# A change to a kernel

A Trainium2 kernel in raw Bass. Each change is traced through the code before it is run; then its result is given, and at the end why.

## The inputs

From the reference program:

~~~python
D_MODEL = 1024
BATCH = 1
SEQ = 256
DEPTH = 1
DEC_BATCH = 8
DEC_SEQ = 4
PAST_LEN = 2048
PAGE_SIZE = 128
N_META = 16
RW_WIDTH = D_MODEL // 2
RW_HEAD_DIM = 64
RW_HEADS = RW_WIDTH // RW_HEAD_DIM
RW_DECAY_LORA = 64
RW_AAA_LORA = 64
RW_GATE_LORA = 128
RW_GN_EPS = RW_HEAD_DIM * 1e-5
GDN_WIDTH = D_MODEL // 2
GDN_HEAD_DIM = 128
GDN_HEADS = GDN_WIDTH // GDN_HEAD_DIM
GDN_CONV = 4
GDN_CHUNK = 64
GDN_CONV_CH = 3 * GDN_WIDTH
N_GROUPS = 4
EXPERTS_PER_GROUP = 8
N_EXPERTS = N_GROUPS * EXPERTS_PER_GROUP
EXPERT_FF = 512
TOP_K_IN_GROUP = 2
RMS_EPS = 1e-6
RW_SIZES = (RW_WIDTH, RW_WIDTH, RW_WIDTH, RW_DECAY_LORA, RW_AAA_LORA, RW_GATE_LORA)
RW_COLS = sum(RW_SIZES)
GDN_COLS = 4 * GDN_WIDTH + 2 * GDN_HEADS
IN_COLS = RW_COLS + GDN_COLS + 2 * D_MODEL
kernel_name = 'hybrid_rwkv7_gdn_hmoe_step'
~~~

The reference program's inputs, by name, type and shape:

~~~text
x_prompt: float32 [1, 256, 1024]
x_sample: float32 [8, 4, 1024]
state_shift: float32 [1, 8, 1024]
state_wkv: float32 [1, 8, 8, 64, 64]
state_conv: float32 [1, 8, 3, 1536]
state_gdn: float32 [1, 8, 4, 128, 128]
meta_tokens: float32 [16, 1024]
norm1_w: float32 [1, 1024]
w_in: float32 [1, 1024, 5896]
mu_shift: float32 [1, 1792]
rw_w0: float32 [1, 512]
rw_w2: float32 [1, 64, 512]
rw_a0: float32 [1, 512]
rw_a2: float32 [1, 64, 512]
rw_g2: float32 [1, 128, 512]
rw_k_k: float32 [1, 512]
rw_k_a: float32 [1, 512]
rw_r_k: float32 [1, 8, 64]
rw_lnx_w: float32 [1, 512]
rw_lnx_b: float32 [1, 512]
gdn_conv_w: float32 [1, 4, 1536]
gdn_A_log: float32 [1, 4]
gdn_dt_bias: float32 [1, 4]
gdn_norm_w: float32 [1, 128]
w_oA: float32 [1, 512, 1024]
w_oB: float32 [1, 512, 1024]
w_o: float32 [1, 1024, 1024]
norm2_w: float32 [1, 1024]
router_g: float32 [1, 1024, 4]
router_g_b: float32 [1, 4]
router_e: float32 [1, 1024, 32]
router_e_b: float32 [1, 32]
moe_w_gate: float32 [1, 32, 1024, 512]
moe_w_up: float32 [1, 32, 1024, 512]
moe_w_down: float32 [1, 32, 512, 1024]
norm_f_w: float32 [1024]
~~~

## The kernel

This version passes the check below. Parts that the changes do not touch are left out, as marked.

~~~python
from contextlib import ExitStack
import numpy as np
import concourse.bass as bass
from concourse import mybir
F32 = mybir.dt.float32
I32 = mybir.dt.int32
ACT = mybir.ActivationFunctionType
ALU = mybir.AluOpType
AX = mybir.AxisListType
P = 128
D = 1024
KD = D // P
NSEQ, TSEQ, META, SEQ = 8, 4, 16, 256
C = 64
COL_META, COL_S, COL_P = 16, 32, 64
N = COL_P + SEQ
NC = N // C
M = N - COL_S
RW_T, QKV_T, Z_T = 14, 12, 4
IN_T = RW_T + QKV_T + Z_T
HR, HG = 8, 4
T4 = 4
# ... lines 23 to 28 stand in the diff
CONVN = XC - 3
class Cols:
    def __init__(self):
        self.at, self.width = {}, 0
    def add(self, name, n):
# ... lines 34 to 36 left out
for _name, _n in (("ident", P), ("ones", P), ("blockones", P), ("center", P), ("sum_r", T4 * 8),
                  ("spread_r", T4 * P), ("sum_g", 8 * 8), ("spread_g", 8 * P), ("gmask0", P),
                  ("gmask1", P), ("incl", N), ("strict", N), ("low", LEVELS * C), ("up", LEVELS * C),
# ... lines 40 to 42 left out
PAR = Cols()
# ... lines 44 to 48 left out
def constants():
# ... lines 50 to 63 left out
    spread = np.broadcast_to((h[:, None, None] == h[None, :, None]), (8, 8, P))
    put("spread_g", spread)
    put("spread_g", spread, 32)
    seq = np.full(C, -1)
# ... lines 68 to 81 left out
    put("seq", np.tile(seq[:, None] == np.arange(NSEQ + 1)[None], (2, 1)))
# ... lines 83 to 94 left out
def build(nc, dram):
    ctx = ExitStack()
    with ctx:
# ... lines 98 to 103 left out
        def K(name):
            return cst[:, CST.at[name][0]:CST.at[name][1]]
        def W(name):
            return par[:, PAR.at[name][0]:PAR.at[name][1]]
        def spread(ap, n):
            return ap.unsqueeze(len(ap.shape)).to_broadcast([*ap.shape, n])
# ... lines 110 to 130 left out
            def take(self, *shape):
                v = at(self.pos, *shape)
                self.pos += int(np.prod(shape))
                return v
# ... lines 135 to 139 left out
        xc = [r.take(XC) for _ in range(2)]
        conv_acc = [r.take(CONVN) for _ in range(2)]
# ... lines 142 to 149 left out
        AR = r.take(T4, NC, 2, C)
# ... lines 151 to 153 left out
        SV = r.take(NC, HR * C)
        BKt = r.take(NC, T4, P)
        PTs = r.take(T4, NC + NSEQ)
# ... lines 157 to 164 left out
        SVm = [r.take(HR * C) for _ in range(2)]
        STr = r.take(T4, P)
# ... lines 167 to 172 left out
        SW = at(proj_at, NSEQ, T4, P)
        assert NSEQ * T4 * P <= RW_T * N
        r = Region(work_at)
        KQ = r.take(HG, NC, 2, C)
        qdec = r.take(HG, N)
        eGb = r.take(HG, N)
# ... lines 179 to 181 left out
        QKD = r.take(NC, HG, C)
        sqg = at(r.pos, 8, N)
        kdec = r.take(NC, HG, P)
        bV = r.take(NC, HG, P)
# ... lines 186 to 192 stand in the diff
        rows = r.take(N)
        srow = r.take(N)
        cols = r.take(NC, P)
# ... lines 196 to 199 left out
        wg_ring = [r.take(2, KD, P) for _ in range(2)]
        wo_ring = [r.take(2, T4, P) for _ in range(2)]
        wf_ring = [r.take(KD, P) for _ in range(2)]
# ... lines 203 to 244 left out
        bank = [ctx.enter_context(nc.psum_tensor(f"bank{i}", [P, 512], F32)) for i in range(8)]
        def bk(i, *shape):
            v = bank[i][:, 0:int(np.prod(shape))]
            if len(shape) > 1:
                names = "abcde"[:len(shape)]
                v = v.rearrange(f"p ({' '.join(names)}) -> p {' '.join(names)}", **dict(zip(names, shape)))
            return v
        S = {n: sem(n) for n in (
            "rms_sq", "rms_mm", "rms_root", "head_sq", "head_sum", "head_root", "head_inv", "head_spread",
            "ld_cst", "ld_par", "ld_x", "xn", "x_packed",
            "ld_w0", "ld_w1", "proj_done", "psum_free", "ab_done",
            "shift_step", "zc_done", "lora_in", "lora_mm", "lora_out", "cum", "exps",
            "bonus_in", "bonus_mm", "bk_done", "gram_r",
# ... lines 258 to 286 left out
        before = {}
# ... lines 288 to 307 left out
            def step(ins):
                count[0] += 1
                ins.then_inc(S[name], 1)
                eng.wait_ge(S[name], count[0])
            return step
        halves = [(0, slice(0, C)), (1, slice(C, P))]
        n_stores = 7
        @block.sync
        def _(sp):
# ... lines 317 to 350 left out
            def load_out(i, k):
                one = dram["w_gab"][bass.ds(i, 1)] if not isinstance(i, int) else dram["w_gab"][i:i + 1]
                two = dram["w_oab"][bass.ds(i, 1)] if not isinstance(i, int) else dram["w_oab"][i:i + 1]
# ... lines 354 to 356 left out
            def load_pair(i, part):
                for k in range(2):
                    if part < 2:
                        src = dram["w_gu"][bass.ds(2 * i + k, 1), :, part].rearrange("a p k c -> p (a k) c")
                        dst = wgu[k][:, part]
                    else:
                        src = dram["w_dn"][bass.ds(2 * i + k, 1)].rearrange("a p k c -> p (a k) c")
# ... lines 364 to 384 left out
            def load_by_experts():
                for ld, _ in parts:
                    sp.wait_ge(S[ld], 32)
                for k in range(2):
                    sp.sem_inc(S[f"ld_e{k}"], 16)
                    sp.sem_inc(S[f"ld_d{k}"], 16)
# ... lines 391 to 408 left out
        def _(pe):
# ... lines 410 to 434 left out
            for part in range(3):
                for t in range(T4):
                    if part:
                        pe.wait_ge(S["lora_out"], T4 * (part - 1) + t + 1)
                    lo = slice(t * P, t * P + P)
                    if part == 0:
                        ins = mm(bk(4 + t, N), W("w2a2")[0:C, lo], xw, start=True, stop=True)
                    elif part == 1:
                        ins = mm(bk(4 + t, N), W("w2a2")[C:P, lo], proj[C:P, 12, :], start=True, stop=True)
                    else:
                        ins = mm(bk(4 + t, N), W("g2")[:, lo], sgx, start=True, stop=True)
                    ins.then_inc(S["lora_mm"], 1)
# ... lines 447 to 462 left out
            pe.wait_ge(S["z_dead"], 1)
# ... lines 464 to 475 left out
            for c in range(NC):
                if c >= 2:
                    pe.wait_ge(S["v_sb"], c - 1)
                for t in range(T4):
                    lo = (8 + t) * N + C * c - C
                    last = pe.transpose(bank[c % 2][:, t * P:t * P + P], flat[:, lo:lo + P], K("ident"))
# ... lines 482 to 484 left out
            for c in range(NC):
                if c >= 2:
                    pe.wait_ge(S["bt_sb"], c - 1)
# ... lines 488 to 496 stand in the diff
                            for t in range(n):
# ... lines 498 to 503 stand in the diff
                            pe.wait_ge(S[f"inv_t1s{slot}"], n_levels - n_jobs + level)
                            for t in range(n):
                                if level < levels - 1:
                                    mm(bank[3 * slot + 1][:, t * P:t * P + P], X_T[:, t, :], T1[:, t, :], start=True, stop=True)
                                last = mm(bank[3 * slot + 2][:, t * P:t * P + P], T1[:, t, :], X_T[:, t, :], start=True, stop=True)
                            last.then_inc(S[f"inv_t2{slot}"], 1)
                pe.wait_ge(S["inv_out"], len(jobs_r) + (len(jobs_g) if name == "g" else 0))
# ... lines 511 to 525 stand in the diff
                for t in range(T4):
                    lhs, rhs = (C0r[:, t, 0, :], K("ident")) if c == 0 else (AR[:, t, c, 0, :], STr[:, t, :])
                    mm(bank[0][0:C, t * P:t * P + P], lhs, rhs, start=True, stop=False)
                    for h in (2 * t, 2 * t + 1):
# ... lines 530 to 549 stand in the diff
                    last.then_inc(S["ch_st"], 1)
                if c:
                    pe.wait_ge(S["ch_y_sb"], c)
                for t in range(T4):
                    lhs, rhs = (K("ident"), C0r[:, t, 1, :]) if c == 0 else (STr[:, t, :], AR[:, t, c, 1, :])
                    mm(bank[3][:, t * C:t * C + C], lhs, rhs, start=True, stop=False)
                    for p_, rows_ in halves:
                        h = 2 * t + p_
                        last = mm(bank[3][rows_, t * C:t * C + C], SV[:, c, h * C:h * C + C], GM[:, c, h, C:P],
# ... lines 559 to 564 stand in the diff
            for t in range(T4):
                last = mm(bank[3][0:8, 0:M], sum_r[:, t, :], gn_sqv[:, t, :], start=(t == 0), stop=(t == T4 - 1))
            last.then_inc(S["head_sum"], 1)
            pe.wait_ge(S["head_inv"], 2)
# ... lines 569 to 595 left out
            for c in range(NC):
                for w_ in range(2):
# ... lines 598 to 600 left out
                    for h in range(HG):
                        src = KQ[:, h, c, 0, :] if w_ == 0 else proj[:, 22 + h, c * C:c * C + C]
                        last = pe.transpose(bank[n % 2][0:C, h * P:h * P + P], src, K("ident"))
                    last.then_inc(S["kv_tr"], 1)
            pe.wait_ge(S["d_done"], 1)
            for c in range(NC):
                if c >= 2:
                    pe.wait_ge(S["ga_done"], c - 1)
                for h in range(HG):
                    last = mm(bank[2 + c % 2][0:C, h * P:h * P + P], KQ[:, h, c, 0, :],
                              KQ[:, h, c].rearrange("p a b -> p (a b)"), start=True, stop=True)
                last.then_inc(S["gram_g"], 1)
# ... lines 613 to 625 stand in the diff
                    pe.wait_ge(S["ch_st_sb"], NC + c)
                for h in range(HG):
# ... lines 628 to 663 stand in the diff
            with pe.Fori(0, KD // 2) as i:
                for s in range(2):
                    pe.wait_ge(S[f"ld_wg{s}"], 32 * i + 32)
                    pe.wait_ge(S["op_free"], 2 * i + s + 1)
                    for g in range(2):
                        for k in range(KD):
                            mm(bk(4 * s + g, M), wg_ring[s][:, g, k, :], xnT[:, k, COL_S:], start=(k == 0), stop=(k == KD - 1))
# ... lines 671 to 809 left out
        def _(act):
# ... lines 811 to 816 left out
            act.sem_inc(S["psum_free"], 2)
            act.sem_inc(S["op_free"], 2)
            act.sem_inc(S["silu_done"], 2)
            def evict(first, end):
                with act.Fori(first, end) as i:
                    for s in range(2):
                        act.wait_ge(S["proj_done"], 2 * i + s + 1)
                        A(proj[:, bass.ds(2 * i + s, 1), :], bk(s, 1, N), ACT.Copy).then_inc(S["psum_free"], 1)
            evict(0, SEG[0])
            act.wait_ge(S["ab_done"], 2)
            A(ab_raw[0:4, :], bank[2][0:4, 0:N], ACT.Copy).then_inc(S["ab_sb"], 1)
            A(ab_raw[32:36, :], bank[3][32:36, 0:N], ACT.Copy).then_inc(S["ab_sb"], 1)
# ... lines 829 to 832 left out
            for part, (dst, bias) in enumerate(((tL, "w0"), (ta, "a0"), (tg, None))):
                for t in range(T4):
                    act.wait_ge(S["lora_mm"], T4 * part + t + 1)
                    if bias:
                        ins = A(dst[:, t, :], bk(4 + t, N), ACT.Sigmoid, bias=W(bias)[:, t:t + 1])
                    else:
                        ins = A(dst[:, t, :], bk(4 + t, N)[:, COL_S:], ACT.Copy)
                    ins.then_inc(S["lora_out"], 1)
# ... lines 841 to 849 left out
            for c in range(NC):
                act.wait_ge(S["v_tr"], c + 1)
                A(SV[C:P, c, :], bank[c % 2][C:P, :], ACT.Copy).then_inc(S["v_sb"], 1)
            for c in range(NC):
                act.wait_ge(S["bt_tr"], c + 1)
                A(BKt[:, c].rearrange("p a b -> p (a b)"), bank[c % 2][:, :], ACT.Copy).then_inc(S["bt_sb"], 1)
            def silu_conv(n):
                act.wait_ge(S["conv_done"], n + 1)
                cv, dst = conv_acc[n % 2], proj[:, RW_T + n, :]
                A(dst[:, COL_S:COL_P].rearrange("p (b t) -> p b t", t=TSEQ),
                  cv[:, 0:7 * NSEQ].rearrange("p (b t) -> p b t", t=7)[:, :, 0:TSEQ], ACT.Silu)
                A(dst[:, COL_META:COL_S], cv[:, 56:56 + META], ACT.Silu)
                A(dst[:, COL_P:], cv[:, 56 + META:], ACT.Silu).then_inc(S["silu_done"], 1)
            def invert(name):
                n_conv = 0
                for two in rounds(name):
                    for slot, _, _, (src, _, n, _, A_T, _, _, _) in two:
# ... lines 867 to 886 stand in the diff
            invert("r")
            act.wait_ge(S["s0_mm"], 1)
            c0 = bk(6, T4, 2, C)
            for x in range(2):
                step(A(C0r[:, :, x, COL_S:], c0[:, :, x, COL_S:], ACT.Copy))
            act.wait_ge(S["sv_zero"], 3)
            act.sem_inc(S["s0_sb"], 1)
            for c in range(NC):
                act.wait_ge(S["ch_rhs"], c + 1)
                A(Rs[0:C, :], bank[0][0:C, :], ACT.Copy).then_inc(S["ch_rhs_sb"], 1)
                act.wait_ge(S["ch_sa"], c + 1)
                A(SV[0:C, c, :], bank[1][0:C, :], ACT.Copy).then_inc(S["ch_sa_sb"], 1)
                act.wait_ge(S["ch_y"], c + 1)
                A(ty[:, :, c * C:c * C + C], bk(3, T4, C), ACT.Copy).then_inc(S["ch_y_sb"], 1)
            for t in range(T4):
                act.wait_ge(S["gn_in"], t + 1)
                ins = A(gn_sqv[:, t, :], ty[:, t, COL_S:], ACT.Square)
            ins.then_inc(S["head_sq"], 1)
            act.wait_ge(S["head_sum"], 2)
            A(small_r[0:8, 0:M], bank[3][0:8, 0:M], ACT.Sqrt, bias=K("gn_eps")[0:8], scale=1.0 / C).then_inc(S["head_root"], 1)
            A(proj[:, RW_T + QKV_T:, :], proj[:, RW_T + QKV_T:, :], ACT.Silu).then_inc(S["z_done"], 1)
            act.wait_ge(S["rwkv_over"], 1)
            act.wait_ge(S["ab_rows"], 1)
            act.wait_ge(S["silu_done"], QKV_T + 2)
# ... lines 911 to 919 left out
            for h in range(HG):
                act.wait_ge(S["g_bc"], 3 * h + 3)
                A(eGb[:, h, :], bk(6, N), ACT.Copy).then_inc(S["g_bc_act"], 1)
# ... lines 923 to 933 left out
            act.wait_ge(S["s0_mm"], 2)
            c0 = bk(6, HG, 2, C)
            step(A(C0g[:, :, 0, COL_S:], c0[:, :, 0, COL_S:], ACT.Copy))
            act.sem_inc(S["s0_k"], 1)
            act.wait_ge(S["sv_zero"], 5)
# ... lines 939 to 945 stand in the diff
            A(sqg_o, oT[:, :, COL_S:], ACT.Square).then_inc(S["head_sq"], 1)
            act.wait_ge(S["head_sum"], 4)
            A(srow[0:8, 0:M], bank[0][0:8, 0:M], ACT.Sqrt, bias=K("eps")[0:8], scale=1.0 / P).then_inc(S["head_root"], 1)
# ... lines 949 to 964 left out
            def dense():
                act.wait_ge(S["gt_tr"], 1)
                A(gateT[0:E, :], bank[7][0:E, 0:3 * P], ACT.Copy).then_inc(S["gateT"], 1)
# ... lines 968 to 974 left out
            def sparse():
                for n in range(6):
                    act.wait_ge(S["xt_tr"], n + 1)
                    A(xtok[:, n // 2, n % 2 * 512:n % 2 * 512 + 512], bank[n % 4][:, :], ACT.Copy).then_inc(S["xtok"], 1)
                def take(i):
                    act.wait_ge(S["sp_gather"], i + 1)
                    for half in range(2):
                        ins = A(xe[:, 4 * half:4 * half + 4, :].rearrange("p k c -> p (k c)"), bank[2 + half][:, :], ACT.Copy)
                    ins.then_inc(S["xe"], 1)
                def pair(i):
# ... lines 985 to 988 left out
                    A(hidT.rearrange("p k c -> p (k c)"), bank[0][:, :], ACT.Copy).then_inc(S["hidT"], 1)
                    act.wait_ge(S["sp_selT"], i + 1)
                    A(selT[:, :], bk(1, 3 * P), ACT.Copy).then_inc(S["selT"], 1)
                    act.wait_ge(S["sp_dn"], i + 1)
                    for half in range(2):
                        ins = A(ye[:, half * 512:half * 512 + 512], bank[4 + half][:, :], ACT.Copy)
                    ins.then_inc(S["sp_ye"], 1)
# ... lines 996 to 1010 left out
        def _(pool):
# ... lines 1012 to 1016 left out
            with pool.Fori(0, QKV_T // 2) as i:
                for s in range(2):
                    n = 2 * i + s
                    pool.wait_ge(S["xc_used"], n + 1)
                    seqs = xc[s][:, 0:7 * NSEQ].rearrange("p (b t) -> p b t", t=7)
                    src = proj[:, bass.ds(n + RW_T, 1), :]
# ... lines 1023 to 1031 left out
                    for d_, s_ in cps:
                        ins = nc.gpsimd.tensor_copy(d_, s_)
                        ins.then_inc(S["xc_step"], 1)
                    pool.wait_ge(S["xc_step"], 12 * i + 6 * s + 6)
                    pool.sem_inc(S["xc_ready"], 1)
        @block.vector
        def _(dve):
            V = nc.vector
            step = own(dve, "dve_own")
            TT, TS, STT, CP = V.tensor_tensor, V.tensor_scalar, V.scalar_tensor_tensor, V.tensor_copy
            step(V.memset(xc[0][:, 56:59], 0.0))
            step(V.memset(xc[1][:, 56:59], 0.0))
            dve.sem_inc(S["xc_init"], 2)
            dve.sem_inc(S["xc_used"], 2)
            dve.sem_inc(S["gu_free"], 2)
            dve.sem_inc(S["acc"], 2)
# ... lines 1048 to 1055 left out
            CP(xnT[:, :, 0:NSEQ], xT[:, :, 0:NSEQ]).then_inc(S["xn"], 1)
# ... lines 1057 to 1059 left out
            dve.sem_inc(S["x_packed"], 1)
            step(V.memset(row_tmp[:, 0:1], 0.0))
            with dve.Fori(0, RW_T) as i:
# ... lines 1063 to 1066 left out
                TT(row_tmp[:, COL_S:COL_P:TSEQ], z[:, 0:NSEQ], z[:, COL_S:COL_P:TSEQ], ALU.subtract).then_inc(S["shift_step"], 1)
# ... lines 1068 to 1070 left out
                STT(z, row_tmp[:, :], W("mu")[:, bass.ds(i, 1)], z, ALU.mult, ALU.add).then_inc(S["shift_step"], 1)
                dve.wait_ge(S["shift_step"], 4 * i + 4)
            dve.sem_inc(S["zc_done"], 1)
# ... lines 1074 to 1105 left out
            TT(t2[:, :, :], t2[:, :, :], spread(W("r_k"), N), ALU.mult).then_inc(S["bonus_in"], 1)
# ... lines 1107 to 1110 left out
            dve.sem_inc(S["z_dead"], 1)
# ... lines 1112 to 1117 left out
            for x in range(2):
# ... lines 1119 to 1121 left out
                v = BK[:, :, 0, x, COL_META:COL_S]
                last = TT(v, v, PTs[:, :, 0:1].to_broadcast([P, T4, META]), ALU.mult)
            step(last)
            dve.sem_inc(S["bar_done"], 1)
            V.memset(SV[0:C], 0.0).then_inc(S["sv_zero"], 1)
            dve.wait_ge(S["v_sb"], NC)
            for p_, rows_ in halves:
                last = V.memset(SW[rows_, :, :, (1 - p_) * C:(2 - p_) * C], 0.0)
            step(last)
            dve.sem_inc(S["z_dead"], 1)
# ... lines 1132 to 1153 stand in the diff
                n_conv, n_out = 0, 0 if name == "r" else len(jobs_r)
                for two in rounds(name):
                    if n_out:
                        dve.wait_ge(S["inv_out"], n_out)
                    n_out += len(two)
                    for slot, n_jobs, n_levels, (_, _, n, _, A_T, X, _, X_T) in two:
                        dve.wait_ge(S[f"inv_at{slot}"], n_jobs + 1)
# ... lines 1161 to 1167 stand in the diff
                            m_low, m_up = over(low[:, level, :], 2 * n), over(up[:, level, :], 2 * n)
                            if level == 0:
                                dve.wait_ge(S[f"inv_t1{slot}"], n_levels + 1)
                                V.copy_predicated(halved(X, n), m_low, bk(3 * slot, HR, C)[:, 0:2 * n, :])\
                                    .then_inc(S[f"inv_upd{slot}"], 1)
                                continue
                            dve.wait_ge(S[f"inv_t2{slot}"], n_levels - n_jobs + level)
                            if level < levels - 1:
# ... lines 1176 to 1183 stand in the diff
                step(V.memset(a, 0.0))
# ... lines 1185 to 1214 stand in the diff
                    v = STr[rows_, :, p_ * C:p_ * C + C]
                    last = TT(v, v, spread(PTs[rows_, :, c], C), ALU.mult)
                step(last)
                for p_, rows_ in halves:
                    v = STr[rows_, :, p_ * C:p_ * C + C]
                    last = TT(v, v, bk(2, T4, P)[rows_, :, p_ * C:p_ * C + C], ALU.add)
                last.then_inc(S["ch_st_sb"], 1)
            for t in range(T4):
                dve.wait_ge(S["gn_d"], t + 1)
                CP(ty[:, t, COL_S:], bk(4 + t, M)).then_inc(S["gn_in"], 1)
# ... lines 1225 to 1237 left out
            dve.sem_inc(S["ab_rows"], 1)
# ... lines 1239 to 1242 left out
            V.tensor_tensor_scan(rows[0:4, :], K("carry")[0:4], srow[0:4, :], 0.0, ALU.mult, ALU.add).then_inc(S["g_cum"], 1)
# ... lines 1244 to 1254 left out
            dve.sem_inc(S["g_kd"], 1)
            for h in range(HG):
                dve.wait_ge(S["g_bc"], 3 * h + 2)
                CP(Dincl[0:C, h, :], bank[4][0:C, 0:N]).then_inc(S["g_bc_dve"], 1)
# ... lines 1259 to 1265 left out
            TS(Dincl[0:C], Dincl[0:C], 0.0, None, ALU.min).then_inc(S["d_arg"], 1)
            STT(cols[0:C, :, 96:100], cols[0:C, :, 32:36], -1.0, ecols[0:C, :, 0:4], ALU.mult, ALU.mult).then_inc(S["ecol2"], 1)
# ... lines 1268 to 1272 left out
            dve.wait_ge(S["silu_done"], QKV_T + 2)
            for t in range(8):
                dve.wait_ge(S["head_spread"], 2 * T4 + t + 1)
                src = proj[:, RW_T + t, :].rearrange("p (c s) -> p c s", s=C)
                ps = bk(1 + t % 2, NC, C)
                if t < 4:
                    ins = STT(KQ[:, t, :, 1, :], src, float(P ** -0.5), ps, ALU.mult, ALU.mult)
                else:
                    ins = TT(KQ[:, t - 4, :, 0, :], src, ps, ALU.mult)
                ins.then_inc(S["kq_done"], 1)
# ... lines 1283 to 1288 left out
            for c in range(NC):
                for w_ in range(2):
                    n = 2 * c + w_
                    dve.wait_ge(S["kv_tr"], n + 1)
                    col = ecols[0:C, c, 4:8] if w_ == 0 else cols[0:C, c, 32:36]
                    TT((kdec, bV)[w_][0:C, c], bk(n % 2, HG, P)[0:C], spread(col, P), ALU.mult).then_inc(S["kv_sb"], 1)
            for c in range(NC):
# ... lines 1296 to 1298 left out
                TT(QKD[0:C, c], ps[:, :, 1, :], Dincl[0:C, :, c * C:c * C + C], ALU.mult).then_inc(S["ga_done"], 1)
            V.memset(C0g[:, :, :, 0:COL_S], 0.0).then_inc(S["sv_zero"], 1)
            dve.wait_ge(S["ga_done"], NC)
# ... lines 1302 to 1327 stand in the diff
                step(TT(Sg, Sg, eGb[:, :, lo:lo + 1].to_broadcast([P, HG, P]), ALU.mult))
                TT(Sg, Sg, bk(2, HG, P), ALU.add).then_inc(S["ch_st_sb"], 1)
            dve.wait_ge(S["head_root"], 4)
            V.reciprocal(srow[0:8, 0:M], srow[0:8, 0:M]).then_inc(S["head_inv"], 1)
            dve.wait_ge(S["z_done"], 1)
            for h in range(HG):
                dve.wait_ge(S["head_spread"], 2 * T4 + 8 + h + 1)
                o = oT[:, h, COL_S:]
                step(STT(o, o, W("gdn_norm"), bk(4 + h, M), ALU.mult, ALU.mult))
            TT(yB[:, :, :], oT[:, :, COL_S:], proj[:, RW_T + QKV_T:, COL_S:], ALU.mult).then_inc(S["yB"], 1)
            with dve.Fori(0, KD // 2) as i:
                for s in range(2):
# ... lines 1340 to 1344 left out
                    TT(merged[:, bass.ds(n, 1), :], sgA[s].unsqueeze(1), sgB[s].unsqueeze(1), ALU.add).then_inc(S["op_merge"], 1)
                    dve.wait_ge(S["op_merge"], n + 1)
                    dve.sem_inc(S["op_free"], 1)
            with dve.Fori(0, KD // 2) as i:
                for s in range(2):
                    n = 2 * i + s
                    dve.wait_ge(S["fin_mm"], n + 1)
                    TT(hT[:, bass.ds(n, 1), :], xT[:, bass.ds(n, 1), COL_S:], bk(s, 1, M), ALU.add).then_inc(S["h_done"], 1)
                    dve.wait_ge(S["h_done"], n + 1)
                    dve.sem_inc(S["op_free"], 1)
# ... lines 1355 to 1384 left out
            dve.sem_inc(S["rt_sum"], 1)
# ... lines 1386 to 1407 left out
            TS(flag, flag_f, CAP + 0.5, None, ALU.is_gt).then_inc(S["flag"], 1)
            CP(acc, hT).then_inc(S["acc_init"], 1)
            dve.wait_ge(S["acc_init"], 1)
            def dense():
                dve.wait_ge(S["gateT"], 1)
                for s in range(2):
                    TS(gsel[s][0:E], gateT[0:E, 0:M], K("ident")[0:E, s:s + 1], None, ALU.mult).then_inc(S["gsel"], 1)
                with dve.Fori(0, E // 2) as i:
                    for s in range(2):
                        e = 2 * i + s
                        dve.wait_ge(S["gb_mm"], e + 1)
                        for f in range(4):
# ... lines 1420 to 1424 left out
                            dve.sem_inc(S["gu_free"], 1)
# ... lines 1426 to 1431 left out
            def sparse():
                dve.sem_inc(S["sp_acc"], 2)
                def select(i):
                    for s in range(2):
                        ins = TT(sel[:, :, s, :], over(K("iota"), 3),
                                 slot[:, :, bass.ds(2 * i + s, 1)].to_broadcast([P, 3, CAP]), ALU.is_equal)
                    ins.then_inc(S["sp_sel"], 1)
                def weigh(i):
                    for s in range(2):
                        ins = TT(selG[:, :, s, :], sel[:, :, s, :],
                                 gate[:, :, bass.ds(2 * i + s, 1)].to_broadcast([P, 3, CAP]), ALU.mult)
                    ins.then_inc(S["sp_selg"], 1)
                def add(i):
# ... lines 1445 to 1493 left out
def kernel(**inputs):
# ... lines 1495 to 1503 left out
    def put(name, a, row=0):
        a = a.reshape(a.shape[0], -1)
        lo = PAR.at[name][0]
# ... lines 1507 to 1540 left out
    for name, shape in SHAPES.items():
        arrays[name] = np.ascontiguousarray(arrays[name])
        assert arrays[name].shape == shape, (name, arrays[name].shape, shape)
        dram[name] = nc.dram_tensor(name, shape, F32, kind="ExternalInput").ap()
    for name, shape in OUT_SHAPES.items():
        dram[name] = nc.dram_tensor(name, shape, F32, kind="ExternalOutput").ap()
# ... lines 1547 to 1556 left out
~~~

## The check

Each version is built for the chip and then run in the instruction-level simulator with its race detector on. The run must end, and the outputs must be finite and agree with the reference within bounds. A version can fail by a data race, a semaphore race, a deadlock, NaN or inf, wrong values, a read of memory that it has not written, or a refusal by the build. The simulator fills memory that was never written with NaN and refuses most reads of bytes that still belong to an earlier tile.

## Change 1, to the kernel above

~~~diff
--- before.py
+++ after.py
@@ -23,6 +23,7 @@
 G, EG, E, FF = 4, 8, 32, 512
 LEVELS = 6
 SEG = (RW_T // 2, 9, 11, 13)
+TAPS = 3
 CAP = 64
 E2 = E + 4
 XC = 7 * NSEQ + 3 + META + SEQ
@@ -186,7 +187,7 @@
         XTg = r.take(NC, HG, C)
         invXg, invTg = ([r.take(T4, P) for _ in range(2)] for _ in range(2))
         Rg = r.take(HG, P)
-        VN = r.take(HG * P)
+        VNs = [r.take(HG * P) for _ in range(2)]
         VNm = [r.take(HG * P) for _ in range(2)]
         Sg = r.take(HG, P)
         C0g = r.take(HG, 2, C)
@@ -488,9 +489,22 @@
                 for t in range(T4):
                     last = pe.transpose(bank[c % 2][:, t * P:t * P + P], BK[:, t, c].rearrange("p a b -> p (a b)"), K("ident"))
                 last.then_inc(S["bt_tr"], 1)
+            def start_states(name, b):
+                r, lo = name == "r", COL_S + TSEQ * b
+                c0 = bk(6, T4, 2, C)
+                if b == 0:
+                    pe.wait_ge(S["ld_sw"], 32 if r else 48)
+                    pe.wait_ge(S["z_dead"], 2)
+                for t in range(T4):
+                    src = AR[:, t, 0, :, lo:lo + TSEQ] if r else KQ[:, t, 0, :, lo:lo + TSEQ]
+                    last = mm(c0[:, t, :, lo:lo + TSEQ], SW[:, b, t, :], src, start=True, stop=True)
+                if b == NSEQ - 1:
+                    last.then_inc(S["s0_mm"], 1)
             def invert(name):
+                done = 0
                 for two in rounds(name):
-                    for level in range(LEVELS):
+                    last_round = len(two) == 1
+                    for level in range(max(j[3][3] for j in two)):
                         now = [j for j in two if level < j[3][3]]
                         for slot, n_jobs, n_levels, (_, _, n, levels, A_T, X, T1, X_T) in now:
                             pe.wait_ge(S[f"inv_upd{slot}"], n_levels + n_jobs + level + 1)
@@ -498,6 +512,10 @@
                                 rhs = K("ident") if level == 0 else X[:, t, :]
                                 last = mm(bank[3 * slot][:, t * P:t * P + P], A_T[:, t, :], rhs, start=True, stop=True)
                             last.then_inc(S[f"inv_t1{slot}"], 1)
+                        if last_round:
+                            for b in range(done, min(done + 2, NSEQ)):
+                                start_states(name, b)
+                            done = min(done + 2, NSEQ)
                         if level == 0:
                             continue
                         for slot, n_jobs, n_levels, (_, _, n, levels, A_T, X, T1, X_T) in now:
@@ -511,15 +529,19 @@
             pe.wait_ge(S["gm_done"], 2 * NC)
             pe.wait_ge(S["bt_sb"], NC)
             invert("r")
-            pe.wait_ge(S["ld_sw"], 32)
-            pe.wait_ge(S["z_dead"], 2)
-            c0 = bk(6, T4, 2, C)
-            for b in range(NSEQ):
-                lo = COL_S + TSEQ * b
+            pe.wait_ge(S["s0_sb"], 1)
+            def sample_state(name, n):
+                k = n + (0 if name == "r" else NSEQ + 1)
+                pe.wait_ge(S["svm"], k + 1)
+                if n >= 3:
+                    pe.wait_ge(S["sm_sb"], n - 2 + (0 if name == "r" else NSEQ))
                 for t in range(T4):
-                    last = mm(c0[:, t, :, lo:lo + TSEQ], SW[:, b, t, :], AR[:, t, 0, :, lo:lo + TSEQ], start=True, stop=True)
-            last.then_inc(S["s0_mm"], 1)
-            pe.wait_ge(S["s0_sb"], 1)
+                    lo = slice(t * P, t * P + P)
+                    if name == "r":
+                        last = mm(bank[4 + n % 2][:, lo], BKt[:, 0, t, :], SVm[n % 2][:, lo], start=True, stop=True)
+                    else:
+                        last = mm(bank[4 + n % 2][:, lo], kdec[0:C, 0, t, :], VNm[n % 2][0:C, lo], start=True, stop=True)
+                last.then_inc(S["sm_mm"], 1)
             for c in range(NC):
                 if c:
                     pe.wait_ge(S["ch_st_sb"], c)
@@ -530,20 +552,17 @@
                         last = mm(bank[0][0:C, h * C:h * C + C], GM[:, c, h, 0:C], SV[:, c, h * C:h * C + C],
                                   start=False, stop=(h % 2 == 1))
                 last.then_inc(S["ch_rhs"], 1)
+                if c:
+                    sample_state("r", 2 * c - 1)
                 pe.wait_ge(S["ch_rhs_sb"], c + 1)
                 for h in range(HR):
                     last = mm(bank[1][0:C, h * C:h * C + C], XTr[0:C, c, h, :], Rs[0:C, h * C:h * C + C], start=True, stop=True)
                 last.then_inc(S["ch_sa"], 1)
+                if c:
+                    sample_state("r", 2 * c)
                 pe.wait_ge(S["ch_sa_sb"], c + 1)
                 if c == 0:
-                    for b in range(NSEQ + 1):
-                        pe.wait_ge(S["svm"], b + 1)
-                        if b >= 2:
-                            pe.wait_ge(S["sm_sb"], b - 1)
-                        for t in range(T4):
-                            last = mm(bank[4 + b % 2][:, t * P:t * P + P], BKt[:, 0, t, :], SVm[b % 2][:, t * P:t * P + P],
-                                      start=True, stop=True)
-                        last.then_inc(S["sm_mm"], 1)
+                    sample_state("r", 0)
                 else:
                     for t in range(T4):
                         last = mm(bank[2][:, t * P:t * P + P], BKt[:, c, t, :], SV[:, c, t * P:t * P + P], start=True, stop=True)
@@ -559,6 +578,7 @@
                                   start=False, stop=True)
                 last.then_inc(S["ch_y"], 1)
             pe.wait_ge(S["ch_y_sb"], NC)
+            pe.wait_ge(S["sm_sb"], NSEQ)
             for t in range(T4):
                 mm(bk(4 + t, M), K("center"), ty[:, t, COL_S:], start=True, stop=True).then_inc(S["gn_d"], 1)
             pe.wait_ge(S["head_sq"], 2)
@@ -613,13 +633,6 @@
             pe.wait_ge(S["ga_done"], NC)
             pe.wait_ge(S["kv_sb"], 2 * NC)
             invert("g")
-            pe.wait_ge(S["ld_sw"], 48)
-            c0 = bk(6, HG, 2, C)
-            for b in range(NSEQ):
-                lo = COL_S + TSEQ * b
-                for h in range(HG):
-                    last = mm(c0[:, h, :, lo:lo + TSEQ], SW[:, b, h, :], KQ[:, h, 0, :, lo:lo + TSEQ], start=True, stop=True)
-            last.then_inc(S["s0_mm"], 1)
             pe.wait_ge(S["s0_sb"], 2)
             for c in range(NC):
                 if c:
@@ -628,36 +641,34 @@
                     lhs, rhs = (C0g[:, h, 0, :], K("ident")) if c == 0 else (KQ[:, h, c, 0, :], Sg[:, h, :])
                     last = mm(bank[0][0:C, h * P:h * P + P], lhs, rhs, start=True, stop=True)
                 last.then_inc(S["ch_rhs"], 1)
+                if c:
+                    sample_state("g", 2 * c - 1)
                 pe.wait_ge(S["ch_rhs_sb"], NC + c + 1)
                 for h in range(HG):
                     last = mm(bank[1][0:C, h * P:h * P + P], XTg[0:C, c, h, :], Rg[0:C, h, :], start=True, stop=True)
                 last.then_inc(S["ch_sa"], 1)
+                if c:
+                    sample_state("g", 2 * c)
                 pe.wait_ge(S["ch_sa_sb"], NC + c + 1)
                 if c == 0:
-                    for b in range(NSEQ + 1):
-                        pe.wait_ge(S["svm"], NSEQ + 1 + b + 1)
-                        if b >= 2:
-                            pe.wait_ge(S["sm_sb"], NSEQ + b - 1)
-                        for h in range(HG):
-                            last = mm(bank[4 + b % 2][:, h * P:h * P + P], kdec[0:C, 0, h, :], VNm[b % 2][0:C, h * P:h * P + P],
-                                      start=True, stop=True)
-                        last.then_inc(S["sm_mm"], 1)
+                    sample_state("g", 0)
                 else:
                     for h in range(HG):
-                        last = mm(bank[2][:, h * P:h * P + P], kdec[0:C, c, h, :], VN[0:C, h * P:h * P + P], start=True, stop=True)
+                        last = mm(bank[2][:, h * P:h * P + P], kdec[0:C, c, h, :], VNs[c > 0][0:C, h * P:h * P + P], start=True, stop=True)
                     last.then_inc(S["ch_st"], 1)
                 if c:
                     pe.wait_ge(S["ch_y_sb"], NC + c)
                 for h in range(HG):
                     lhs, rhs = (K("ident"), C0g[:, h, 1, :]) if c == 0 else (Sg[:, h, :], qdec[:, h, c * C:c * C + C])
                     mm(bank[3][:, h * C:h * C + C], lhs, rhs, start=True, stop=False)
-                    last = mm(bank[3][:, h * C:h * C + C], VN[0:C, h * P:h * P + P], QKD[0:C, c, h, :], start=False, stop=True)
+                    last = mm(bank[3][:, h * C:h * C + C], VNs[c > 0][0:C, h * P:h * P + P], QKD[0:C, c, h, :], start=False, stop=True)
                 last.then_inc(S["ch_y"], 1)
             pe.wait_ge(S["head_sq"], 4)
             for h in range(HG):
                 last = mm(bank[0][0:8, 0:M], sum_g[:, h, :], sqg_o[:, h, :], start=(h == 0), stop=(h == HG - 1))
             last.then_inc(S["head_sum"], 1)
             pe.wait_ge(S["head_inv"], 4)
+            pe.wait_ge(S["sm_sb"], 2 * NSEQ)
             for h in range(HG):
                 mm(bk(4 + h, M), spread_g[0:8, h, :], srow[0:8, 0:M], start=True, stop=True).then_inc(S["head_spread"], 1)
             pe.wait_ge(S["yB"], 1)
@@ -867,20 +878,26 @@
                         for odd in range(2):
                             ins = A(blocks(A_T, odd, n), heads(src, odd), ACT.Copy)
                         ins.then_inc(S[f"inv_at{slot}"], 1)
-                    for level in range(LEVELS):
-                        if name == "r" and 0 < n_conv <= QKV_T:
-                            silu_conv(n_conv - 1)
-                        n_conv += 1
+                    for level in range(max(j[3][3] for j in two)):
                         for slot, n_jobs, n_levels, (_, _, n, levels, _, _, T1, _) in two:
                             if 0 < level < levels:
                                 act.wait_ge(S[f"inv_t1{slot}"], n_levels + level + 1)
                                 A(T1[:, 0:n].rearrange("p a b -> p (a b)"), bank[3 * slot][:, 0:n * P], ACT.Copy)\
                                     .then_inc(S[f"inv_t1s{slot}"], 1)
+                        if name == "r":
+                            for tile in range(QKV_T):
+                                if (4 * tile + 3) // TAPS == n_conv - 1:
+                                    silu_conv(tile)
+                        n_conv += 1
                     for slot, n_jobs, n_levels, (_, dst, n, levels, _, _, _, X_T) in two:
                         act.wait_ge(S[f"inv_upd{slot}"], n_levels + n_jobs + levels + 1)
                         for odd in range(2):
                             ins = A(heads(dst, odd), blocks(X_T, odd, n), ACT.Copy)
                         ins.then_inc(S["inv_out"], 1)
+                if name == "r":
+                    for tile in range(QKV_T):
+                        if (4 * tile + 3) // TAPS >= n_conv - 1:
+                            silu_conv(tile)
             act.wait_ge(S["gm_done"], 2 * NC)
             act.wait_ge(S["at_zero"], 1)
             nc.scalar.preload_act_table(ACT.Silu)
@@ -939,7 +956,7 @@
             act.sem_inc(S["s0_sb"], 1)
             for c in range(NC):
                 act.wait_ge(S["ch_sa"], NC + c + 1)
-                A(VN[0:C, :], bank[1][0:C, :], ACT.Copy).then_inc(S["ch_sa_sb"], 1)
+                A(VNs[c > 0][0:C, :], bank[1][0:C, :], ACT.Copy).then_inc(S["ch_sa_sb"], 1)
                 act.wait_ge(S["ch_y"], NC + c + 1)
                 A(oT[:, :, c * C:c * C + C], bk(3, HG, C), ACT.Copy).then_inc(S["ch_y_sb"], 1)
             act.wait_ge(S["ch_y_sb"], 2 * NC)
@@ -1132,22 +1149,20 @@
             V.memset(C0r[:, :, :, 0:COL_S], 0.0).then_inc(S["sv_zero"], 1)
             V.memset(STr, 0.0).then_inc(S["sv_zero"], 1)
             cw = W("conv").rearrange("p (q j) -> p q j", q=QKV_T)
-            def convolve(n):
-                dve.wait_ge(S["xc_ready"], n + 1)
-                dve.wait_ge(S["silu_done"], n + 1)
-                for j in range(4):
-                    w_ = cw[:, n, j:j + 1]
-                    x = xc[n % 2][:, j:j + CONVN]
-                    if j == 0:
-                        ins = TS(conv_acc[n % 2], x, w_, None, ALU.mult)
-                    else:
-                        ins = STT(conv_acc[n % 2], x, w_, conv_acc[n % 2], ALU.mult, ALU.add)
-                    if j < 3:
-                        ins.then_inc(S["conv_step"], 1)
-                        dve.wait_ge(S["conv_step"], 3 * n + j + 1)
-                ins.then_inc(S["conv_done"], 1)
-                dve.wait_ge(S["conv_done"], n + 1)
-                dve.sem_inc(S["xc_used"], 1)
+            def convolve(n, j):
+                w_, x, acc_ = cw[:, n, j:j + 1], xc[n % 2][:, j:j + CONVN], conv_acc[n % 2]
+                if j == 0:
+                    dve.wait_ge(S["xc_ready"], n + 1)
+                    dve.wait_ge(S["silu_done"], n + 1)
+                    TS(acc_, x, w_, None, ALU.mult).then_inc(S["conv_step"], 1)
+                elif j < 3:
+                    dve.wait_ge(S["conv_step"], 3 * n + j)
+                    STT(acc_, x, w_, acc_, ALU.mult, ALU.add).then_inc(S["conv_step"], 1)
+                else:
+                    dve.wait_ge(S["conv_step"], 3 * n + 3)
+                    STT(acc_, x, w_, acc_, ALU.mult, ALU.add).then_inc(S["conv_done"], 1)
+                    dve.wait_ge(S["conv_done"], n + 1)
+                    dve.sem_inc(S["xc_used"], 1)
             low = K("low").rearrange("p (l c) -> p l c", l=LEVELS).bitcast(I32)
             up = K("up").rearrange("p (l c) -> p l c", l=LEVELS).bitcast(I32)
             def invert(name):
@@ -1161,7 +1176,7 @@
                         CP(X[:, 0:n, :], over(K("ident"), n))
                         step(CP(X_T[:, 0:n, :], over(K("ident"), n)))
                         V.copy_predicated(halved(X_T, n), over(up[:, 0, :], 2 * n), halved(A_T, n)).then_inc(S[f"inv_upd{slot}"], 1)
-                    for level in range(LEVELS):
+                    for level in range(max(j[3][3] for j in two)):
                         for slot, n_jobs, n_levels, (_, _, n, levels, _, X, _, X_T) in two:
                             if level >= levels:
                                 continue
@@ -1176,8 +1191,9 @@
                                 V.copy_predicated(halved(X, n), m_low, bk(3 * slot + 1, HR, C)[:, 0:2 * n, :])
                             V.copy_predicated(halved(X_T, n), m_up, bk(3 * slot + 2, HR, C)[:, 0:2 * n, :])\
                                 .then_inc(S[f"inv_upd{slot}"], 1)
-                        if name == "r" and n_conv < QKV_T:
-                            convolve(n_conv)
+                        if name == "r":
+                            for tap in range(TAPS * n_conv, min(TAPS * n_conv + TAPS, 4 * QKV_T)):
+                                convolve(tap // 4, tap % 4)
                         n_conv += 1
             dve.wait_ge(S["psum_free"], IN_T + 2)
             for a in invA:
@@ -1185,30 +1201,37 @@
             dve.sem_inc(S["at_zero"], 1)
             dve.wait_ge(S["gm_done"], 2 * NC)
             invert("r")
-            for c in range(NC):
-                if c == 0:
-                    dve.wait_ge(S["ch_sa_sb"], 1)
-                    dve.wait_ge(S["ld_sw"], 32)
-                    dve.wait_ge(S["s0_mm"], 1)
-                    for b in range(NSEQ + 1):
-                        if b >= 2:
-                            dve.wait_ge(S["sm_mm"], b - 1)
-                        TS(SVm[b % 2], SV[:, 0, :], K("seq")[:, b:b + 1], None, ALU.mult).then_inc(S["svm"], 1)
-                        if b < NSEQ:
-                            for p_, rows_ in halves:
-                                v = SW[rows_, b, :, p_ * C:p_ * C + C]
-                                last = TT(v, v, spread(PTs[rows_, :, NC + b], C), ALU.mult)
-                            step(last)
-                        dve.wait_ge(S["sm_mm"], b + 1)
-                        for p_, rows_ in halves:
-                            src = bk(4 + b % 2, T4, P)[rows_, :, p_ * C:p_ * C + C]
-                            if b < NSEQ:
-                                v = SW[rows_, b, :, p_ * C:p_ * C + C]
-                                last = TT(v, v, src, ALU.add)
-                            else:
-                                last = CP(STr[rows_, :, p_ * C:p_ * C + C], src)
-                        last.then_inc(S["sm_sb" if b < NSEQ else "ch_st_sb"], 1)
-                    continue
+            def mask_r(n):
+                b = NSEQ if n == 0 else n - 1
+                if n >= 2:
+                    dve.wait_ge(S["sm_mm"], n - 1)
+                TS(SVm[n % 2], SV[:, 0, :], K("seq")[:, b:b + 1], None, ALU.mult).then_inc(S["svm"], 1)
+            def sample_r(n):
+                b = n - 1
+                for p_, rows_ in halves:
+                    v = SW[rows_, b, :, p_ * C:p_ * C + C]
+                    last = TT(v, v, spread(PTs[rows_, :, NC + b], C), ALU.mult)
+                step(last)
+                dve.wait_ge(S["sm_mm"], n + 1)
+                for p_, rows_ in halves:
+                    v = SW[rows_, b, :, p_ * C:p_ * C + C]
+                    last = TT(v, v, bk(4 + n % 2, T4, P)[rows_, :, p_ * C:p_ * C + C], ALU.add)
+                last.then_inc(S["sm_sb"], 1)
+            dve.wait_ge(S["ch_sa_sb"], 1)
+            mask_r(0)
+            mask_r(1)
+            dve.wait_ge(S["sm_mm"], 1)
+            for p_, rows_ in halves:
+                last = CP(STr[rows_, :, p_ * C:p_ * C + C], bk(4, T4, P)[rows_, :, p_ * C:p_ * C + C])
+            last.then_inc(S["ch_st_sb"], 1)
+            mask_r(2)
+            dve.wait_ge(S["ld_sw"], 32)
+            dve.wait_ge(S["s0_mm"], 1)
+            for c in range(1, NC):
+                for n in (2 * c - 1, 2 * c):
+                    sample_r(n)
+                    if n + 2 <= NSEQ:
+                        mask_r(n + 2)
                 dve.wait_ge(S["ch_st"], c)
                 dve.wait_ge(S["ch_y"], c + 1)
                 for p_, rows_ in halves:
@@ -1302,26 +1325,34 @@
             invert("g")
             dve.wait_ge(S["s0_k"], 1)
             TT(C0g[:, :, 1, COL_S:], bk(6, HG, 2, C)[:, :, 1, COL_S:], eGb[:, :, COL_S:COL_P], ALU.mult).then_inc(S["sv_zero"], 1)
+            def mask_g(n):
+                b = NSEQ if n == 0 else n - 1
+                if n >= 2:
+                    dve.wait_ge(S["sm_mm"], NSEQ + 1 + n - 1)
+                TS(VNm[n % 2][0:C], VNs[0][0:C, :], K("seq")[0:C, b:b + 1], None, ALU.mult).then_inc(S["svm"], 1)
+            def sample_g(n):
+                b, lo = n - 1, COL_S + TSEQ * n - 1
+                step(TT(SW[:, b], SW[:, b], eGb[:, :, lo:lo + 1].to_broadcast([P, HG, P]), ALU.mult))
+                dve.wait_ge(S["sm_mm"], NSEQ + 1 + n + 1)
+                TT(SW[:, b], SW[:, b], bk(4 + n % 2, HG, P), ALU.add).then_inc(S["sm_sb"], 1)
             for c in range(NC):
                 dve.wait_ge(S["ch_rhs"], NC + c + 1)
                 step(TT(Rg[0:C], bk(0, HG, P)[0:C], spread(cols[0:C, c, 96:100], P), ALU.mult))
                 TT(Rg[0:C], Rg[0:C], bV[0:C, c], ALU.add).then_inc(S["ch_rhs_sb"], 1)
                 if c == 0:
                     dve.wait_ge(S["ch_sa_sb"], NC + 1)
+                    mask_g(0)
+                    mask_g(1)
+                    dve.wait_ge(S["sm_mm"], NSEQ + 2)
+                    CP(Sg, bk(4, HG, P)).then_inc(S["ch_st_sb"], 1)
+                    mask_g(2)
                     dve.wait_ge(S["ld_sw"], 48)
-                    for b in range(NSEQ + 1):
-                        if b >= 2:
-                            dve.wait_ge(S["sm_mm"], NSEQ + 1 + b - 1)
-                        TS(VNm[b % 2][0:C], VN[0:C, :], K("seq")[0:C, b:b + 1], None, ALU.mult).then_inc(S["svm"], 1)
-                        if b < NSEQ:
-                            lo = COL_S + TSEQ * b + TSEQ - 1
-                            step(TT(SW[:, b], SW[:, b], eGb[:, :, lo:lo + 1].to_broadcast([P, HG, P]), ALU.mult))
-                        dve.wait_ge(S["sm_mm"], NSEQ + 1 + b + 1)
-                        if b < NSEQ:
-                            TT(SW[:, b], SW[:, b], bk(4 + b % 2, HG, P), ALU.add).then_inc(S["sm_sb"], 1)
-                        else:
-                            CP(Sg, bk(4 + b % 2, HG, P)).then_inc(S["ch_st_sb"], 1)
+                    dve.wait_ge(S["s0_mm"], 2)
                     continue
+                for n in (2 * c - 1, 2 * c):
+                    sample_g(n)
+                    if n + 2 <= NSEQ:
+                        mask_g(n + 2)
                 dve.wait_ge(S["ch_st"], NC - 1 + c)
                 dve.wait_ge(S["ch_y"], NC + c + 1)
                 lo = c * C + C - 1
~~~

### Trace

1. The diff, in order.
   - TAPS = 3 is added. VN becomes VNs, two buffers of 512 fp32, in Region(work_at).
   - PE: start_states writes bank 6 two sequences per level in a single-job round. Level loops end at the round's largest level count.
   - PE r: the start-state block goes. sample_state(name, n) on banks 4/5 is spread over chunks, using svm, sm_sb and sm_mm.
   - PE before gn_d: a wait on sm_sb 8 is added.
   - PE g: same split; VN is read as VNs[c > 0]; a wait on sm_sb 16 precedes head_spread.
   - ACT: silu_conv is re-placed by tap index with a tail loop. VNs[c > 0] is the eviction target.
   - DVE: convolve(n, j) does one tap. mask_r/sample_r and mask_g/sample_g replace the nine-step loops.

2. Space. VNs adds 2 KiB per partition. Region sizes are left out, so no total can be formed. `sqg = at(r.pos, 8, N)` covers 8*320 = 2560 elements, and kdec behind it is 5*4*128 = 2560. That overlay lies before VNs and does not move. Buffers after VNs shift by 512 elements through take().

3. Do the rounds give start_states eight sequences? NC = 5, so r has five chunks of eight heads. invXg holds T4 head pairs, so g packs its 20 heads into three jobs (or five at one chunk each). Either is odd, so a round with one job exists. The job table is left out. Chunk 0 carries 16 meta columns and 4-long sequences, so it needs at least 4 levels; full chunks need 6. With the smallest last round (4 levels), b runs 0-1, 2-3, 4-5, 6-7, and b = 7 increments s0_mm. With 6 levels, `min(done + 2, NSEQ)` makes the last ranges empty. The call sits before `if level == 0: continue`, so level 0 counts.

4. Inputs and bank of start_states. A single job uses slot 0, banks 0-2; bank 6 is separate. Who used bank 6 before? In r, PE waited gm_done 2*NC. In g, ACT reads bank 6 for eGb before its invert copies. inv_upd needs DVE, which needs inv_at from those later ACT copies, and the Trainium skill gives ScalarE a strict FIFO queue. PE can only reach the last round after that chain. SW is guarded by ld_sw 32 or 48 and z_dead 2. DVE raises the second z_dead before its invert("r"), so no cycle there. The SP lines that issue the loads are left out. Each matmul is start=True, stop=True and nothing accumulates across them, so clearing bank 6's written-bits does no harm. Columns 32..63 are all filled, which is what `c0[:, :, x, COL_S:]` reads. KQ[:, t, 0, :, lo..] has the same 2 by 4 shape as AR's slice.

5. Taps. 12 tiles need 48 taps at 3 per slot, so 16 slots. Three r rounds give 18 slots at 6+6+6, or 16 at 6+6+4. Both suffice.
   - j = 0 raises conv_step to 3n+1; j = 1 waits 3n+1; j = 2 waits 3n+2; j = 3 waits 3n+3 and raises conv_done to n+1. Each in-place read waits on its own writer.
   - Tile n's first tap waits silu_done n+1. With the seed of 2 that means silu n-2 finished, so conv_acc[n % 2] is free.
   - xc_used rises only after conv_done n+1 is waited, so Pool cannot refill xc early.

6. ACT's placement. The last tap of tile t falls in slot (4t+3)//3: 1, 2, 3, 5, 6, 7, 9, 10, 11, 13, 14, 15. ACT runs it at n_conv = slot + 1. With 16 slots the loop handles up to slot 14 and the tail takes `>= 15`, tile 11. With 18 slots the loop reaches 16 and the tail takes none. Each tile is done once, in order.

7. Can DVE and ACT block each other? DVE starts tile n in slot 4n//3 and needs silu n-2, which ACT runs in slot (4n-2)//3, not later. n = 3: slot 4 against slot 3. n = 11: slot 14 against 14. Within slot 14 ACT first copies T1, which needs inv_upd of slot 13, issued by DVE before slot 13's taps. It then needs conv_done of tile 9 (slot 13) for silu 9, which is the one awaited. Between rounds, inv_out needs only inv_upd, given before the taps, and silus of the preceding slot. No cycle.

8. Sample order in r. n = 0 is meta (b = 8); n = 1..8 are b = 0..7.
   - DVE: mask 0, mask 1, wait sm_mm 1, CP bank 4 into STr, ch_st_sb 1, mask 2 (sm_mm 1).
   - PE c = 0: sample 0 waits svm 1.
   - c = 1: PE waits ch_st_sb 1, so bank 4's reader is done; then samples 1 (svm 2) and 2 (svm 3). DVE does sample 1 (sm_mm 2), mask 3 (sm_mm 2), sample 2 (sm_mm 3), mask 4.
   - c = 2: PE sample 3 on bank 5 waits sm_sb 1, given by sample 1; sample 4 waits sm_sb 2.
   - c = 4: samples 7 and 8 wait sm_sb 5 and 6, and svm 8 and 9. Masks stop at n+2 = 8, so svm ends at 9, sm_mm at 9, sm_sb at 8.
   SVm[n % 2] is rewritten only after sm_mm n-1, the reader two back.

9. Could DVE stall PE in r? DVE c = 1 waits sm_mm 2 and 3 before ch_st 1; PE issues both samples before ch_st, needing masks made earlier. Later chunks repeat this.

10. g counts. k = n + 9, so sample 0 waits svm 10. mask_g waits 9+n-1 and sample_g 9+n+1. PE n >= 3 waits sm_sb 8+n-2. At c = 1 PE waits ch_st_sb NC+1 = 6: r gave 1+4, Sg's CP gives the sixth, so bank 4 is free for n = 2. DVE at c answers ch_rhs before its samples; PE's sample 2c-1 before ch_rhs_sb needs a mask from chunk c-1. For c = 2, mask 3 and sm_sb 9 come from c = 1. No cycle. eGb column: COL_S + 4n - 1 for n = 1 is 35, the last column of sequence 0, equal to the old 32+4*0+3.

11. VNs. Masks up to n = 8 read VNs[0] during c = 3. ACT writes VNs[1] for c >= 1, so it never overwrites them. Every PE read uses the same `c > 0`. VNs[1] at c = 2 is rewritten after ch_sa of c = 2, and ACT's own wait on ch_y of c = 1 has passed. In r, masks read SV[:, 0, :], and ACT later writes only SV[0:C, c, :].

12. Same-engine reads. The scaled SW goes through step() before the add. STr and Sg, written by CP, are next read after waiting ch_st, which PE issues after ch_st_sb. SW is changed only after s0_mm 1 or 2, so start states read it intact.

13. Banks 4-7 after the loops. gn_d waits sm_sb 8, so DVE's reads of banks 4/5 are finished; without it, ch_y_sb alone would not order them. head_spread waits sm_sb 16. The 16-KiB PSUM map is otherwise untouched. Removed waits on ld_sw 32/48, z_dead 2 and s0_mm all reappear, at b == 0 or before the first sample.

14. Weighing. No certain fault appears. The riskiest new access is sample n's write of bank 4 + n % 2 beside DVE's deferred read, closed by `pe.wait_ge(S["sm_sb"], n - 2 ...)` and, for n = 2, by ch_st_sb. The residual risk is in lines left out: the job table, region limits and SP's load waits. The forecast is that the version passes.

Verdict before the run: it passes the check (chance of passing: 86 in 100).

### Result

The version passed the check.

## Why change 1 passed

A near version failed with a data race:

~~~text
PsumBankConflict: PSUM bank conflict (core 0): PE WRITE(bank4) and the earlier DVE READ(bank4) both use PSUM bank 4, partitions 0-31, and nothing orders them: the earlier instruction is DVE instruction #286 and engine PE is only synchronized with DVE instructions through #279.
Prior Instruction I-3834 : DVE TensorTensor wait:S[sm_mm]>=9 out=[dt.float32@sb_arena_set+8192:[[41100, 64], [128, 4], [1, 64]]] in=[dt.float32@sb_arena_set+8192:[[41100, 64], [128, 4], [1, 64]], dt.float32@bank4_set:[[512, 64], [128, 4], [1, 64]]] op=AluOpType.add 
[cut]
~~~

From that version to this one:

~~~diff
--- before.py
+++ after.py
@@ -579,4 +579,5 @@
                 last.then_inc(S["ch_y"], 1)
             pe.wait_ge(S["ch_y_sb"], NC)
+            pe.wait_ge(S["sm_sb"], NSEQ)
             for t in range(T4):
                 mm(bk(4 + t, M), K("center"), ty[:, t, COL_S:], start=True, stop=True).then_inc(S["gn_d"], 1)
@@ -668,4 +669,5 @@
             last.then_inc(S["head_sum"], 1)
             pe.wait_ge(S["head_inv"], 4)
+            pe.wait_ge(S["sm_sb"], 2 * NSEQ)
             for h in range(HG):
                 mm(bk(4 + h, M), spread_g[0:8, h, :], srow[0:8, 0:M], start=True, stop=True).then_inc(S["head_spread"], 1)
~~~

The weakest place is the end of the r loop. Samples 7 and 8 now run in the last chunk, c = 4. `sample_r(8)` waits sm_mm 9 and reads bank `4 + n % 2`, which is 4. PE's last wait on DVE's `ch_st_sb` is for 4, given in chunk 3, and sample 8's own `sm_sb` wait reaches only 6. `ch_y_sb` comes from ACT and says nothing about DVE's read. PE then writes `bk(4 + t, M)` for `gn_d`, beginning with bank 4. Only `pe.wait_ge(S["sm_sb"], NSEQ)` orders that write after the read.

The near version lacked it. The message names a PE write to bank 4 against a DVE TensorTensor with `wait:S[sm_mm]>=9`, which is sample 8 of r, and says nothing orders them. The rule is in the message and in the Trainium skill's PSUM page: two engines may not use one bank and quadrant at once. In the earlier kernel all nine samples ran at c = 0, and `ch_st_sb` 1, raised by the last of them and awaited at c = 1, protected these banks.

Inside the loops, the `n - 2` wait covers n >= 3 and `ch_st_sb` covers n = 2. The g wait for 2 * NSEQ was not shown necessary: `head_inv` 4 comes from a DVE reciprocal issued after those reads.

On a chip. No chip run of this version is shown, and a pass in the simulator leaves that open.

The trace in hindsight. The forecast was right. Step 13 decided it: "without it, `ch_y_sb` alone would not order them" is exactly what the near version's message shows. Steps 8 and 10 close the reuse of banks 4 and 5 inside the loops, and their counts hold. Step 14 ranked the in-loop reuse above the end of the r loop, where the near version failed. Step 3 rested on the left-out job table and guessed the number of jobs, and step 5's three r rounds rested on it too. The pass settles in the simulator that all start states are made and that the loops do not deadlock; it does not confirm the guessed table. Region limits and the SP loads also proved sufficient there.

To carry over. When work that shares PSUM banks is spread from the first loop trip to the last, check that the next user of those banks after the loop waits on the engine that reads them last, not merely on another engine's final eviction.
